# Two-layer modulated trunk with convolution mixers, layer norms and routed experts

A Trainium2 kernel in Tile, and a series of changes to it. Each change is traced through the code, then its result is given.

Each of the two layers multiplies a mixer's output by its weights in `Out.run`, normalises the rows of `X`, routes 512 tokens to 32 experts, and works through the experts in the passes of `PASSES`. Most weights stream through a six-slot `ring` filled on `nc.sync`, while most temporaries share the 21 slots of tag `w2`. Normalised rows are kept as a high part `nh` and a low part `nl`; `gather` multiplies both by one-hot matrices and applies the scale and offset in `maps`. The expert outputs are weighted by `ws` and added back into `X`, by `combine` for every pass but the last. The framework derives slots and semaphores from the tiles each instruction reads and writes.

## The inputs

The reference program's inputs, by name, type and shape:

~~~text
x: float32 [1, 512, 1024]
c: float32 [1, 1024]
ada_w: float32 [2, 1024, 6144]
ada_b: float32 [2, 6144]
a_w_in: float32 [1, 1024, 2048]
a_b_in: float32 [1, 2048]
a_w_dw: float32 [1, 31, 1024]
a_b_dw: float32 [1, 1024]
a_ln_g: float32 [1, 1024]
a_ln_b: float32 [1, 1024]
a_w_out: float32 [1, 1024, 1024]
a_b_out: float32 [1, 1024]
b_w_in: float32 [1, 1024, 3072]
b_w_dw: float32 [1, 3, 1024]
b_w_out: float32 [1, 1024, 1024]
mix_ln_g: float32 [2, 1024]
mix_ln_b: float32 [2, 1024]
ffn_ln_g: float32 [2, 1024]
ffn_ln_b: float32 [2, 1024]
r_w_group: float32 [2, 1024, 4]
r_b_group: float32 [2, 4]
r_w_expert: float32 [2, 1024, 32]
r_b_expert: float32 [2, 32]
e_w_gate: float32 [2, 32, 1024, 512]
e_w_up: float32 [2, 32, 1024, 512]
e_w_down: float32 [2, 32, 512, 1024]
~~~

## The kernel

This version passes the check below. Parts that the changes do not touch are left out, as marked.

~~~python
from collections import deque
from contextlib import ExitStack
from itertools import zip_longest
import concourse.bass as bass
import concourse.tile as tile
from concourse import mybir
from concourse._compat import with_exitstack
F32 = mybir.dt.float32
F32R = mybir.dt.float32r
BF = mybir.dt.bfloat16
I32 = mybir.dt.int32
AF = mybir.ActivationFunctionType
OP = mybir.AluOpType
AX = mybir.AxisListType
ET = mybir.EngineType
D = 1024
SEQ = 512
KD = 8
NQ = 4
DEPTH = 2
NE = 32
NG = 4
CAP = 64
TAPS = 31
ALPHA = (2.0 * DEPTH) ** 0.25
EPS = 1e-5
RING = 6
NW2 = 21
LAST = 4
BIG = 1e30
FAR = 4096.0
PASSES = ((2, 2), (1, 1, 1, 1), (4,), (2, 2), (3, 1), (2, 2), (3, 1), (2, 1, 1), (2, 2), (3, 1), (2, 2), (3, 1),
          (2, 2), (1, 1, 1, 1))
NP = len(PASSES)
SLOTS = [n for p in PASSES for n in p]
FIRST = [sum(len(p) for p in PASSES[:g]) for g in range(NP)]
RANKS = [-2, -1] + [0] * (NE - 2)
for _r, _p in enumerate(sorted(range(2, NE), key=lambda p: (-SLOTS[p], p))):
    RANKS[_p] = _r
STEPS = (0, 1, 1, 1, 1, 1, 1, 0)
SHIFT = ((1, 1), (1, 3), (1, 5), (0, 0))
TAPS_PE = (0, 0, 0, 0, 0, 0, 0, 10)
TAPS_G = (12, 12, 12, 12, 12, 11, 11, 6)
@with_exitstack
def trunk_kernel(ctx: ExitStack, tc: tile.TileContext, x, c, ada_w, ada_b, a_w_in, a_b_in, a_w_dw, a_b_dw,
# ... lines 46 to 49 left out
    sb = ctx.enter_context(tc.tile_pool(name="sb", bufs=1))
    pp = ctx.enter_context(tc.tile_pool(name="pp", bufs=1, space=bass.MemoryType.PSUM))
    ctx.enter_context(tc.manual_schedule())
    V, S, G, PE = nc.vector, nc.scalar, nc.gpsimd, nc.tensor
    def T(shape, dt, tag, bufs=1):
        return sb.tile(shape, dt, name=tag, tag=tag, bufs=bufs)
    def W(shape, dt=F32):
        return sb.tile(shape, dt, name="w2", tag="w2", bufs=NW2)
    def M(shape, dt=F32):
        return sb.tile(shape, dt, name="w4", tag="w4", bufs=4)
    PB = {"a": 4, "b": 2, "c": 2}
    def P(tag, shape=(128, 512)):
        return pp.tile(list(shape), F32, name="p" + tag, tag=tag, bufs=PB[tag])
    def bc(ap, shape):
        return ap.to_broadcast(shape)
    todo, have = deque(), deque()
    state = {"out": 0}
    ids = {}
    def pump(n=RING):
        while todo and state["out"] < n:
            have.append(todo.popleft()())
            state["out"] += 1
    def unit():
        return have.popleft()
    def done(n=1):
        state["out"] -= n
        pump()
    def R(shape):
        return sb.tile(shape, F32, name="ring", tag="ring", bufs=RING)
# ... lines 79 to 110 left out
        def f():
            t = R([128, 4, D])
            nc.sync.dma_start(t, w[h * 512:(h + 1) * 512, :].rearrange("(k p) n -> p k n", p=128))
            return t
# ... lines 115 to 122 left out
    def parts_of_pass(n):
        return [(s, z, h) for h in range(2) for z in range(2) for s in range(n)] + \
               [(s, 2, u) for u in range(2) for s in range(n)]
# ... lines 126 to 142 left out
    def q_ada(i, r):
        return [u_ada(i, r, kp) for kp in range(4)]
# ... lines 145 to 166 left out
    RC = {}
    def prow(E, t, r, ap):
        n = ap.shape[0]
        E.dma_start(rows[t][r:r + n, :], ap)
        return r + n
    r = prow(nc.sync, 0, 0, c.rearrange("o (r p) -> (o r) p", p=128))
    prow(nc.sync, 0, r, ada_b.rearrange("l (r p) -> (l r) p", p=128))
    X = T([128, NQ, D], F32, "X")
# ... lines 175 to 177 left out
    for name, ap in (("b_in", a_b_in), ("b_dw", a_b_dw), ("ln_g", a_ln_g), ("ln_b", a_ln_b), ("b_out", a_b_out),
                     ("mg", mix_ln_g), ("mb", mix_ln_b), ("fg", ffn_ln_g), ("fb", ffn_ln_b)):
        RC[name] = r
        r = prow(nc.sync, 1, r, ap.rearrange("l (r p) -> (l r) p", p=128))
        if name == "b_out":
            pump(2)
    n1 = r
    prow(nc.sync, 2, 0, a_w_dw[0, :16].rearrange("k (r p) -> (k r) p", p=128))
    prow(nc.sync, 3, 0, a_w_dw[0, 16:].rearrange("k (r p) -> (k r) p", p=128))
    prow(nc.sync, 4, 0, b_w_dw[0].rearrange("k (r p) -> (k r) p", p=128))
    pump()
    def half(q, h):
        return X[:, q, h * 512:(h + 1) * 512]
    def load_router(i):
        t = W([128, KD, NG + NE])
        S.dma_start(t[:, :, :NG], r_w_group[i].rearrange("(k p) n -> p k n", p=128))
        S.dma_start(t[:, :, NG:], r_w_expert[i].rearrange("(k p) n -> p k n", p=128))
        return t
    def fold_router(i, rw, aff, off):
        p = P("b")
        for k in range(KD):
            PE.matmul(p[:, :NG + NE], bc(off[:, k:k + 1], [128, 128]), rw[:, k, :], start=k == 0, stop=k == KD - 1)
        def finish():
            V.tensor_add(rb[:, i, :], rb[:, i, :], p[:, :NG + NE])
            V.tensor_mul(rw, rw, bc(aff[:, :, None], [128, KD, NG + NE]))
        return finish
    def by_rows(aff, off):
        p = P("b")
        t = W([8, 2, 128])
        for z, a in enumerate((aff, off)):
            PE.transpose(p[:8, z * 128:(z + 1) * 128], a, ident)
        S.activation(t.rearrange("k z c -> k (z c)"), p[:8, :256], AF.Copy)
        r = T([128, 2, 8], F32, "aff8")
        for z in range(2):
            for k in range(KD):
                S.dma_start(r[16 * k:16 * k + 16, z, :], t[k:k + 1, z, :].rearrange("o (a j) -> o a j", j=8))
        return r[:, 0], r[:, 1]
    IOTA = dict(allow_small_or_imprecise_dtypes=True)
    jp = W([128, 128], I32)
    G.iota(jp, pattern=[[1, 128]], base=0, channel_multiplier=-1)
    ident = T([128, 128], F32, "ident")
    V.tensor_scalar(ident, jp, 0.0, None, op0=OP.is_equal)
    before = T([128, 128], BF, "before")
    V.tensor_scalar(before, jp, 0.0, None, op0=OP.is_gt)
    ones_b = T([128, 128], BF, "ones_b")
    V.memset(ones_b, 1.0)
# ... lines 224 to 230 left out
    U = T([128, KD * SEQ], F32, "RC")
    ut = [U[:, (nb % 4) * 544:(nb % 4) * 544 + TAPS - 1 + SEQ] for nb in range(KD)]
    for nb in range(4):
        G.memset(ut[nb][:, :TAPS - 1], 0.0)
    slot = T([128, 128], F32, "slot")
    G.iota(slot, pattern=[[1, 128]], base=0, channel_multiplier=0, **IOTA)
    rev = T([128, NE], F32, "rev")
    G.iota(rev, pattern=[[-1, NE]], base=NE, channel_multiplier=0, **IOTA)
    lim = T([1, 8], F32, "lim")
    G.iota(lim, pattern=[[CAP, 8]], base=0, channel_multiplier=0, **IOTA)
    ecol = T([NE, 4], F32, "ecol")
    G.iota(ecol[:, 0:1], pattern=[[0, 1]], base=0, channel_multiplier=1, **IOTA)
    V.tensor_scalar(ecol[:, 1:2], ecol[:, 0:1], -1.0, float(NE), op0=OP.mult, op1=OP.add)
    V.tensor_scalar(ecol[:, 2:3], ecol[:, 0:1], 2.0, None, op0=OP.is_ge)
# ... lines 245 to 268 left out
    def columns(t, n, dst):
        p = P("b")
        PE.transpose(p[:, :n], rows[t][:n, :], ident[:n, :n])
        S.activation(dst, p[:, :n], AF.Copy)
    def pcol(name, j, n=1):
        return colP[:, RC[name] + j:RC[name] + j + n]
# ... lines 275 to 280 left out
    class Ada:
        def __init__(self, i, v, tag, n=2):
            self.i, self.v, self.n, self.tag, self.k, self.p = i, v, n, tag, 0, None
        def step(self, n=1):
            for _ in range(n):
                if self.p is None:
                    self.p = P(self.tag, (128, 256 * self.n))
                w = unit()
                c = 256 * self.n
                for kk in range(4 // self.n):
                    for j in range(4):
                        PE.matmul(self.p[32 * j:32 * j + 32, :], cw[:, self.k, :], w[:, kk, j * c:(j + 1) * c],
                                  start=self.k == 0, stop=self.k == KD - 1)
                    self.k += 1
                done()
            return self
        def copy(self):
            self.s = W([128, 256 * self.n])
            S.activation(self.s, self.p, AF.Copy)
            return self
        def finish(self):
            i, s, n = self.i, self.s, 2 * self.n
            q = P(self.tag, (128, 256 * self.n))
            for b in range(n):
                PE.transpose(q[:, b * 128:(b + 1) * 128], s[:, b * 128:(b + 1) * 128], ident)
            o = self.v * 8
            z = slice(o, o + 4 * n)
            V.tensor_add(mods[i][:, z].rearrange("p (j b) -> p b j", b=n),
                         q.rearrange("p (b j r) -> p b j r", b=n, r=32)[:, :, :, 0],
                         colA[:, 8 + i * 48:][:, z].rearrange("p (j b) -> p b j", b=n))
            for v in (1, 2, 4, 5):
                if self.v <= v < self.v + self.n:
                    V.tensor_scalar(mod(i, v), mod(i, v), 1.0, None, op0=OP.add)
    class AdaV(Ada):
        def __init__(self, i, v, tag, room):
            super().__init__(i, v, tag, 1)
            self.acc, self.s = room[:2], room[2][:, :256]
        def step(self):
            w = unit()
            for kk in range(4):
                for h in range(2):
                    src, a = w[:, kk, h * 512:(h + 1) * 512], self.acc[h]
                    if self.k == 0:
                        V.tensor_scalar(a, src, cact[:, :1], None, op0=OP.mult)
                    else:
                        V.scalar_tensor_tensor(a, src, cact[:, self.k:self.k + 1], a, op0=OP.mult, op1=OP.add)
                self.k += 1
            done()
            return self
# ... lines 330 to 336 left out
    class AdaP(AdaV):
        def __init__(self, i, v, tag, room):
            super().__init__(i, v, tag, room)
            self.z, self.w, self.at = room[3:], None, 0
        def step(self, n):
            for j in range(self.at, min(16, self.at + n)):
                if j % 8 == 0:
                    self.w = unit()
                src, a = self.w[:, j % 8 // 2, j % 2 * 512:j % 2 * 512 + 512], self.acc[j % 2]
                z = a if j < 2 else self.z[j % len(self.z)]
                S.activation(z, src, AF.Copy, scale=cact[:, j // 2:j // 2 + 1])
                if j >= 2:
                    G.tensor_add(a, a, z)
                if j % 8 == 7:
                    done()
                self.at = j + 1
    def mod(i, v):
        return mods[i][:, v * 8:v * 8 + 8]
    def affine(g, b, sc, sh):
        a = T([128, KD], F32, "affA", 2)
        o = T([128, KD], F32, "affB", 2)
        V.tensor_mul(a, g, sc)
        V.tensor_mul(o, b, sc)
        V.tensor_add(o, o, sh)
        return a, o
    def row(cols, scale=1.0, tag="b"):
        res = []
        for h in range(2):
            p = P(tag)
            for b in range(4):
                PE.transpose(p[:, b * 128:(b + 1) * 128], bc(cols[:, h * 4 + b:h * 4 + b + 1], [128, 128]), ident)
            res.append(W([128, 512]))
            S.activation(res[h], p, AF.Copy, scale=scale)
        return res
    def split(hi, lo, x, E=None):
        S.activation(hi, x, AF.Copy)
        (E or V).tensor_sub(lo, x, hi.bitcast(F32))
    def mm3(p, ah, al, bh, bl, start, stop):
        PE.matmul(p, ah, bh, start=start, stop=False)
        PE.matmul(p, ah, bl, start=False, stop=False)
        PE.matmul(p, al, bh, start=False, stop=stop)
    def spread(halves, then=None, between=None):
        st = T([128, 2, 6], F32, "bst", 2)
        for h in range(2):
# ... lines 381 to 389 left out
    def invert(mv):
        V.reciprocal(mv[:, 2:3], mv[:, 2:3])
        V.tensor_scalar(mv[:, 3:4], mv[:, 0:1], mv[:, 2:3], -1.0, op0=OP.mult, op1=OP.mult)
    def ln(q, then=None):
        mv = spread([half(q, 0), half(q, 1)], then)
        invert(mv)
        for h in range(2):
            if h:
                V.tensor_scalar(half(q, h), half(q, h), mv[:, 2:3], mv[:, 3:4], op0=OP.mult, op1=OP.add)
            else:
                S.activation(half(q, h), half(q, h), AF.Identity, bias=mv[:, 3:4], scale=mv[:, 2:3])
# ... lines 401 to 416 left out
    def scale_rows(q, a, o):
        for h in range(2):
            G.tensor_mul(half(q, h), half(q, h), a[h])
            G.tensor_add(half(q, h), half(q, h), o[h])
    class Out:
        def __init__(self, grow, inner):
            self.w, self.grow, self.ws, self.u, self.ready = [unit(), unit()], grow, {}, {}, -1
            self.inner = inner
        def fold(self, k):
            self.ws[k] = []
            for h in range(2):
                z = self.w[k // 4][:, k % 4, h * 512:(h + 1) * 512]
                if self.inner:
                    G.tensor_mul(z, z, self.grow[h])
                hi = W([128, 512], F32R)
                S.activation(hi, z, AF.Copy)
                self.ws[k].append((hi, W([128, 512], F32R), z))
        def low(self, k):
            self.ready = k
            for hi, lo, z in self.ws[k]:
# ... lines 437 to 439 left out
        def early(self, k, u):
            t = W([128, 512], F32R), W([128, 512], F32R)
            split(*t, u)
            self.u[k] = t
        def run(self, uT, pre, uh, ul, extra, turn, copies, logits, choose, fill, hook):
            def u(k):
                if k not in self.u:
                    pre(k)
                    S.activation(uh[:, k, :], uT[k // 2][:, k % 2, :], AF.Copy)
            def u_low(k):
                if k not in self.u:
                    V.tensor_sub(ul[:, k, :], uT[k // 2][:, k % 2, :], uh[:, k, :].bitcast(F32))
                    self.u[k] = uh[:, k, :], ul[:, k, :]
            def prod(k, q, halves=(0, 1)):
                qs = slice(q * 128, (q + 1) * 128)
                ukh, ukl = self.u[k]
                for h in halves:
                    mm3(acc[q, h], ukh[:, qs], ukl[:, qs], *self.ws[k][h][:2], start=k == 0, stop=k == KD - 1)
            last = range(KD - LAST, KD)
            u(0)
            if extra:
                self.low(0)
            u_low(0)
            if extra:
                rnd.copy().finish()
                self.fold(1)
            u(1)
            acc = {(q, h): P("bcaa"[q]) for q in range(NQ) for h in range(2)}
            for k in range(KD):
                if k + 1 < KD:
                    if k + 1 > self.ready:
                        self.low(k + 1)
                    u_low(k + 1)
                if k + 2 < KD:
                    self.fold(k + 2)
                    u(k + 2)
                if extra:
                    if k == 0:
                        for q in range(NQ):
                            extra(q)
                if k not in last:
                    for q in range(NQ):
                        prod(k, q)
                if extra:
                    side_ada.step(2)
            for q in range(NQ):
                if q < 3:
                    for k in last:
                        prod(k, q)
                    if q == 2:
                        turn(0)
                else:
                    for h in range(2):
                        for k in last:
                            prod(k, q, (h,))
                        if h == 0:
                            turn(1)
                for h in range(2):
                    t = acc[q, h]
                    if not self.inner:
                        t = W([128, 512])
                        V.tensor_mul(t, acc[q, h], self.grow[h])
                    V.scalar_tensor_tensor(half(q, h), half(q, h), ALPHA, t, op0=OP.mult, op1=OP.add)
                ln(q, (lambda: copies(q - 2)) if q >= 2 else None)
                if q < 3:
                    hook("high", q)
            turn(2)
            copies(2)
            logits(0)
            logits(1)
            hook("low", 0)
            if extra:
                side_ada.s = W([128, 256])
                side_ada.copy()
                done()
            turn(3)
            copies(3)
            hook("high", 3)
            hook("low", 1)
            logits(2)
            logits(3)
            choose()
            fill.step(2)
    xT = [M([128, 2, SEQ]) for _ in range(4)]
    for k in range(KD):
        p = P("a")
        for q in range(NQ):
            PE.transpose(p[:, q * 128:(q + 1) * 128], X[:, q, k * 128:(k + 1) * 128], ident)
        if k % 2:
            S.activation(xT[k // 2][:, k % 2, :], p, AF.Copy)
        else:
            V.tensor_copy(xT[k // 2][:, k % 2, :], p)
    Ada(0, 1, "b", 1).step(2).copy().finish()
    hT = T([128, KD, SEQ], F32, "RB")
    for k in range(KD):
        if k % 3 == 2:
            S.activation(hT[:, k, :], xT[k // 2][:, k % 2, :], AF.Copy, scale=mod(0, 1)[:, k:k + 1])
        else:
            V.tensor_scalar(hT[:, k, :], xT[k // 2][:, k % 2, :], mod(0, 1)[:, k:k + 1], None, op0=OP.mult)
    def columns_of_taps():
        for t, n, dst in ((1, n1, colP), (2, 128, dwc[:, :128]), (3, 120, dwc[:, 128:]), (4, 24, dwb)):
            columns(t, n, dst)
    class Shift:
        def spread(self):
            self.c = W([128, KD, 32])
            V.tensor_copy(self.c, bc(mod(0, 0)[:, :, None], [128, KD, 32]))
        def step(self, w):
            p = P("b", (128, 128))
            for k in range(KD):
                for j in range(4):
                    z = slice(j % 2 * 128, j % 2 * 128 + 128)
                    PE.matmul(p[32 * j:32 * j + 32, :], self.c[:, k, :], w[:, k, j // 2, z],
                              start=k == 0, stop=k == KD - 1)
            self.s = W([128, 128])
            S.activation(self.s, p, AF.Copy)
        def finish(self):
            q = P("b", (128, 128))
            PE.transpose(q, self.s, ident)
            V.tensor_add(shb.rearrange("p (h e) -> p h e", h=2),
                         q.rearrange("p (h e r) -> p h e r", h=2, r=32)[:, :, :, 0],
                         pcol("b_in", 0, 16).rearrange("p (h e) -> p h e", h=2)[:, :, :2])
    uT = [M([128, 2, SEQ]) for _ in range(4)]
    vt = [uT[k // 2][:, k % 2, :] for k in range(KD)]
    def conv(nb):
        u = ut[nb]
        def src(j):
            return u[:, j:j + SEQ], dwc[:, j * 8 + nb:j * 8 + nb + 1]
        ne, ng = TAPS_PE[nb], TAPS_G[nb]
# ... lines 568 to 615 left out
    for nb in range(KD):
# ... lines 617 to 671 left out
        if nb == 5:
            grow = row(mod(0, 2), tag="a")
            gbc = T([128, KD], F32, "gbc")
            V.scalar_tensor_tensor(gbc, pcol("b_out", 0, 8), 1.0 / ALPHA, mod(0, 2), op0=OP.mult, op1=OP.mult)
        if nb == 6:
            gb = row(gbc, tag="a")
    pick = W([128, NQ, 128])
    G.memset(pick, 0.0)
# ... lines 680 to 684 left out
    S.activation(warm, epst, AF.Sqrt)
    aff, off = affine(pcol("mg", 0, 8), pcol("mb", 0, 8), mod(0, 4), mod(0, 3))
    state["out"] += 1
    rnd.step()
    moments(KD - 1)
    fold_rest = fold_router(0, rw, aff, off)
    mm = W([128, 4, 128])
    S.activation(mm[:, 0], pm[:, 0], AF.Square)
    V.tensor_copy(mm[:, 1], pm[:, 0])
    V.tensor_sub(mm[:, 0], pm[:, 1], mm[:, 0])
    S.activation(mm[:, 2], mm[:, 0], AF.Sqrt, bias=epst, scale=1.0)
    S.activation(warm, epst, AF.Silu)
    V.reciprocal(mm[:, 2], mm[:, 2])
    V.scalar_tensor_tensor(mm[:, 3], mm[:, 1], -1.0, mm[:, 2], op0=OP.mult, op1=OP.mult)
    fold_rest()
    maps = by_rows(aff, off)
    res = Out(grow, False)
    room = R([128, 8, 512])
    side_ada = AdaP(1, 1, "c", [room[:, n] for n in range(6)])
    res.fold(0)
    rsb = [P("a") for _ in range(2)]
    for z in range(2):
        for q in range(NQ):
            PE.matmul(rsb[z][:, q * 128:(q + 1) * 128], pick[:, q, :], mm[:, 2 + z], start=True, stop=True)
    rnd.step()
    def add_bias(q):
        for h in range(2):
            G.tensor_add(half(q, h), half(q, h), gb[h])
    def conv_norm(k):
        V.tensor_mul(vt[k], vt[k], rsb[0])
        V.tensor_add(vt[k], vt[k], rsb[1])
        S.activation(vt[k], vt[k], AF.Silu, bias=pcol("ln_b", k), scale=pcol("ln_g", k))
        if k == 0:
            for z in range(2):
# ... lines 719 to 721 left out
                else:
                    S.activation(t, rsb[z], AF.Copy)
                rsb[z] = t
    pre = conv_norm
    for i in range(DEPTH):
        small = W([128, 512])
        def part(o, *shape):
            n = 1
            for d in shape:
# ... lines 731 to 736 left out
        O = T([128, NQ, NE], BF, "r_O")
# ... lines 738 to 741 left out
        def turn(q):
            hr[q] = [P("b", (128, 4, 128)) for _ in range(2)]
            for k in range(KD):
                PE.transpose(hr[q][k // 4][:, k % 4, :], X[:, q, k * 128:(k + 1) * 128], ident)
        def copies(q):
            for h in range(2):
                t = W([128, 4, 128])
                if h and q == NQ - 1:
                    V.tensor_copy(t, hr[q][h])
                else:
                    S.activation(t, hr[q][h], AF.Copy)
                hr[q][h] = t
        def logits(q):
            p = P("a")
            for k in range(KD):
                PE.matmul(p[:, :3 * (NG + NE)].rearrange("p (r n) -> p r n", r=3), hr[q][k // 4][:, k % 4, :],
                          bc(rw[:, k, None, :], [128, 3, NG + NE]), start=k == 0, stop=k == KD - 1)
            V.tensor_add(Lg[:, q, :], p[:, :NG], rb[:, i, :NG])
            V.tensor_add(Ew[:, q, :], p[:, NG:NG + NE], rb[:, i, NG:])
        o1, o2 = W([128, NQ, NE]), W([128, NQ, NE])
        Lg, Ew = part(0, NQ, NG), part(16, NQ, NE)
        El, e1, e2 = [t.rearrange("p q (g e) -> p (q g) e", g=NG) for t in (Ew, o1, o2)]
        Fl = lambda t: t.rearrange("p a b -> p (a b)")
        def first_max(dst, m, src, kk):
            sh = list(src.shape)
            V.tensor_reduce(m, src, axis=AX.X, op=OP.max)
            yield
            V.tensor_tensor(dst, src, bc(m[:, :, None], sh), op=OP.is_equal)
            yield
            V.tensor_mul(dst, dst, bc(rev[:, None, NE - sh[2]:], sh))
            yield
            V.tensor_reduce(kk, dst, axis=AX.X, op=OP.max)
            yield
            V.tensor_tensor(dst, dst, bc(kk[:, :, None], sh), op=OP.is_equal)
        def choose():
            for _ in zip_longest(first_max(e1, Fl(m1), El, Fl(kk)), first_max(go, gm, Lg, kg)):
                pass
            V.scalar_tensor_tensor(Ew, o1, -BIG, Ew, op0=OP.mult, op1=OP.add)
            for _ in first_max(e2, Fl(m2), El, Fl(kk)):
                pass
            V.tensor_add(O, o1, o2)
            V.tensor_mul(by_group(O), by_group(O), bc(go[:, :, :, None], [128, NQ, NG, NE // NG]))
        def by_group(t):
            return t.rearrange("p q (g e) -> p q g e", g=NG)
        def hook(what, q):
            qs = slice(q * 128, (q + 1) * 128)
            hi, lo, x = nh[:, :, qs], nl[:, :, qs], X[:, q, :].rearrange("p (n k) -> p k n", k=KD)
            if what == "high":
                S.activation(hi, x, AF.Copy)
            else:
                V.tensor_sub(lo, x, hi.bitcast(F32))
        res.run(uT, pre, nh, nl, None if i else add_bias, turn, copies, logits, choose, flex, hook)
        cnt = P("b")
        for q in range(NQ):
# ... lines 796 to 800 left out
        for q in range(NQ):
            for j in range(q):
                PE.matmul(pos[:, q, :NE], ones_b, O[:, j, :], start=j == 0, stop=False)
            PE.matmul(pos[:, q, :NE], before, O[:, q, :], start=q == 0, stop=True)
        flex.step(flex.n - 1).copy()
        VW = W([128, 2, NQ, NE])
        V.scalar_tensor_tensor(VW[:, 0], pos[:, :, :NE], FAR, O, op0=OP.add, op1=OP.mult)
        V.tensor_scalar(VW[:, 0], VW[:, 0], -FAR, None, op0=OP.add)
        def hits(dst, e):
            V.tensor_tensor(dst, bc(slot[:, None, :dst.shape[2]], dst.shape), bc(e[:, :, None], dst.shape),
                            op=OP.is_equal)
        def onehot(t, g, at):
            o = s = 0
            while s < len(PASSES[g]):
                n = PASSES[g].count(PASSES[g][s])
                c = 32 * PASSES[g][s]
                e = FIRST[g] + s
                sh = [128, t.shape[1], n, c]
                V.tensor_tensor(t[:, :, o:o + n * c].rearrange("p q (n c) -> p q n c", c=c),
                                bc(slot[:, None, None, :c], sh), bc(at[:, :, e:e + n, None], sh), op=OP.is_equal)
                s += n
                o += n * c
        def pair(Q, at, passes=(0, 1), t=None):
            t = t or [W([128, 2, 256], F32R) for _ in range(2)]
            for h in range(2):
                for j in passes:
                    onehot(t[h][:, :, j * 128:j * 128 + 128], 2 * Q + j, at[:, 2 * h:2 * h + 2])
            return t
        def oh(Q, q, j=None):
            r = ohs[Q][q // 2][:, q % 2, :]
            return r if j is None else r[:, j * 128:j * 128 + 128]
        def xe(Q, k, j=None):
            r = xes[Q][k // 4][:, k % 4, :]
            return r if j is None else r[:, j * 128:j * 128 + 128]
        def gather(Q, k0):
            if k0 == 0:
                xes.append([M([128, 4, 256]) for _ in range(2)])
            p = P("c", (128, 2, 256))
            for k in (k0, k0 + 1):
                for q in range(NQ):
                    for part, src in enumerate((nh, nl)):
                        PE.matmul(p[:, k - k0], src[:, k, q * 128:(q + 1) * 128], oh(Q, q), start=q == 0 and part == 0,
                                  stop=q == NQ - 1 and part == 1)
            affe, offe = maps
            k = k0
            S.activation(xe(Q, k), p[:, 0], AF.Identity, bias=offe[:, k:k + 1], scale=affe[:, k:k + 1])
            k = k0 + 1
            V.tensor_scalar(xe(Q, k), p[:, 1], affe[:, k:k + 1], offe[:, k:k + 1], op0=OP.mult, op1=OP.add)
        xes = []
        ohs = [pair(0, VW[:, 0], (0,))]
        rk = W([NE, 3, NE])
        kc = T([NE, 2], F32, "r_kc")
        V.memset(rk[:, 1, :], 1.0)
        V.scalar_tensor_tensor(rk[:, 0, :], cnt[:NE, :NE], 2.0 * NE, rev[:NE, :], op0=OP.mult, op1=OP.add)
        V.scalar_tensor_tensor(kc[:, 1:2], cntc[:NE, :1], 2.0 * NE, ecol[:, 1:2], op0=OP.mult, op1=OP.add)
        S.activation(kc[:, 0:1], cntc[:NE, :1], AF.Copy)
        V.scalar_tensor_tensor(rk[:, 2, 2:], rk[:, 0, 2:], kc[:, 1:2], rk[:, 1, 2:], op0=OP.is_gt, op1=OP.mult,
                               accum_out=kc[:, 1:2])
        V.tensor_scalar(kc[:, 1:2], kc[:, 1:2], ecol[:, 2:3], ecol[:, 3:4], op0=OP.mult, op1=OP.add)
        perm = rk[:, 0, :]
        V.tensor_scalar(perm, rank, kc[:, 1:2], None, op0=OP.is_equal)
        hook("low", 2)
        def by_expert(z):
            p = P("a")
            for q in range(NQ):
                PE.transpose(p[:NE, q * 128:(q + 1) * 128], VW[:, z, q, :], ident)
            t = W([NE, 512])
            S.activation(t, p[:NE, :], AF.Copy)
            return t
        def by_place(t, tag):
            p = P("a", (128, NQ, 128))
            for q in range(NQ):
                PE.matmul(p[:, q, :NE], t[:, q * 128:(q + 1) * 128], perm, start=True, stop=True)
            d = T([128, NQ, NE], F32, tag)
            V.tensor_copy(d, p[:, :, :NE])
            return d
        def places(t):
            p = P("a", (128, NQ, 128))
            for q in range(NQ):
                PE.matmul(p[:, q, :NE], t[:, q * 128:(q + 1) * 128], perm, start=True, stop=True)
            n = W([128, NQ, NE])
            G.iota(n, pattern=[[128, NQ], [0, NE]], base=0, channel_multiplier=1, **IOTA)
            d = W([128, NQ, 4 * NE], F32R)
            z = d.rearrange("p q (e z) -> p q e z", z=4)
            V.tensor_copy(z[:, :, :, 0], p[:, :, :NE])
            V.tensor_sub(z[:, :, :, 1], p[:, :, :NE], z[:, :, :, 0].bitcast(F32))
            V.tensor_copy(z[:, :, :, 2], n)
            V.tensor_copy(z[:, :, :, 3], n)
            return d
        t = by_expert(0)
        flex.finish()
        if i == 0:
            side_ada.finish()
        Vd = by_place(t, "Vd")
        pair(0, Vd, (1,), ohs[0])
        hook("low", 3)
        pid = P("a")
        PE.matmul(pid[:1, :NE], ecol[:, 0:1], perm, start=True, stop=True)
        PE.matmul(pid[:1, NE:2 * NE], kc[:, 0:1], perm, start=True, stop=True)
        ids[i] = T([1, NE], I32, "ids")
        V.tensor_copy(ids[i], pid[:1, :NE])
        gather(0, 0)
        nbf = W([1, 2, NE, 8])
        V.tensor_tensor(nbf[:, 0], bc(lim[:, None, :], [1, NE, 8]), bc(cap[:, :, None], [1, NE, 8]), op=OP.add)
        V.tensor_tensor(nbf[:, 1], bc(pid[:1, NE:2 * NE, None], [1, NE, 8]), nbf[:, 0], op=OP.is_gt)
        nbi = T([1, NE + 1], I32, "nbi")
        V.tensor_sub(ge, Lg, bc(gm[:, :, None], [128, NQ, NG]))
        S.activation(ge, ge, AF.Exp)
        V.tensor_sub(m2, m2, m1)
        S.activation(m2, m2, AF.Exp)
        V.tensor_reduce(gw, ge, axis=AX.X, op=OP.add)
        V.reciprocal(gw, gw)
        V.tensor_scalar(w1, m2, 1.0, None, op0=OP.add)
        V.reciprocal(w1, w1)
        V.tensor_mul(go, go, bc(gw[:, :, None], [128, NQ, NG]))
        V.tensor_mul(w1, w1, go)
        V.tensor_mul(m2, m2, w1)
        V.tensor_mul(by_group(o1), by_group(o1), bc(w1[:, :, :, None], [128, NQ, NG, NE // NG]))
        V.tensor_mul(by_group(o2), by_group(o2), bc(m2[:, :, :, None], [128, NQ, NG, NE // NG]))
        V.tensor_add(VW[:, 1], o1, o2)
        def counts():
            nbs = W([1, NE + 1])
            V.tensor_reduce(nbs[:, :NE], nbf[:, 1], axis=AX.X, op=OP.add)
            V.tensor_reduce(nbs[:, NE:], nbs[:, :NE], axis=AX.X, op=OP.max)
            V.tensor_copy(nbi, nbs)
        def slots_of(ohq, e, kind, C=None):
            n = len(kind)
            p = P("c")
            for q in range(NQ):
                PE.matmul(p[:, :4 * n], ohq(q), Wd[:, q, 4 * e:4 * e + 4 * n], start=q == 0, stop=q == NQ - 1)
            w = T([128, 10], F32, "ws", 4)
            if n == 1:
                V.tensor_reduce(w[:, 8:9], p[:, :2], axis=AX.X, op=OP.add)
            else:
                V.scalar_tensor_tensor(w[:, :2 * n].rearrange("p (n z) -> p n z", z=2),
                                       p[:, :4 * n].rearrange("p (n z) -> p n z", z=4)[:, :, :2], 1.0,
                                       bc(side[kind][:, :, None], [128, n, 2]), op0=OP.mult, op1=OP.mult,
                                       accum_out=w[:, 8:9])
            V.tensor_copy(w[:, 9:10], p[:, 2:3])
            if C is None:
                C = W([128, 512], F32R)
            for q in range(NQ):
                V.tensor_scalar(C[:, q * 128:(q + 1) * 128], slot, 128.0 * q, w[:, 9:10], op0=OP.add, op1=OP.is_equal)
            return w[:, 8:9], C
        def add_out(q, d, p):
            V.tensor_add(half(q, d), half(q, d), p)
        def combine(pend, j):
            if pend is not None:
                C, ys = pend
                q, d = divmod(j, 2)
                p = P("b")
                for z in range(2):
                    PE.matmul(p, C[:, q * 128:(q + 1) * 128], ys[d][z], start=z == 0, stop=z == 1)
                add_out(q, d, p)
# ... lines 955 to 1006 left out
        def blocks(j):
            return nc.values_load(nbi[:1, j:j + 1], min_val=0, max_val=SEQ // CAP)
# ... lines 1009 to 1023 left out
        def residual(q, tag):
            sums[q] = [P(tag), P(tag)]
            for d in range(2):
                PE.matmul(sums[q][d], ident, half(q, d), start=True, stop=False)
        pend = None
        for g, kind in enumerate(PASSES):
# ... lines 1030 to 1041 left out
            def piece(y):
                while len(tiles) <= y // 2:
                    tiles.append(unit())
                return tiles[y // 2][:, y % 2].rearrange("p (k n) -> p k n", k=4)
            def release(y):
                nonlocal free
                while 2 * free + 2 <= y:
                    done()
                    free += 1
            pgu = [P("a"), P("a")]
            for t in range(2 * KD):
# ... lines 1053 to 1055 left out
                for s, a, b in cols:
                    PE.matmul(pgu[z][a:b, :], xe(Q, k, j)[:, a:b],
                              w[s][:, t % 4, :], start=k == 0,
                              stop=k == KD - 1)
                if t % 4 == 3:
                    release((t // 4 + 1) * ns)
                if g == 1:
                    if t == 1:
                        arow, brow = row(pcol("mg", i * 8, 8), ALPHA), row(pcol("mb", i * 8, 8), ALPHA)
                        for q in range(NQ):
                            scale_rows(q, arow, brow)
                    for item in {7: (0,), 9: (1, 2), 11: (3, 4), 13: (5, 6)}.get(t, ()):
                        combine(pend, item)
                elif t in (4, 8, 12):
                    combine(pend, t // 2 - 2)
                    combine(pend, t // 2 - 1)
                if g == 0:
                    if t in (1, 4, 6):
                        gather(0, {1: 2, 4: 4, 6: 6}[t])
                    elif t == 11:
                        counts()
                        ohs.append(pair(1, Vd))
                if i == 0 and g == NP - 1 and t == 1:
                    nxt_aff = affine(pcol("fg", 0, 8), pcol("fb", 0, 8), mod(1, 1), mod(1, 0))
                if i == DEPTH - 1 and g == NP - 1 and t == 13:
                    arow, brow = row(pcol("fg", i * 8, 8)), row(pcol("fb", i * 8, 8))
                if t == 12 and g:
                    ws, C = slots_of(ohq, FIRST[g], kind)
            hid = W([128, 512])
            S.activation(hid, pgu[0], AF.Silu)
            if g == NP - 1:
                S.activation(warm, epst, AF.Sqrt)
            V.tensor_mul(hid, hid, pgu[1])
            if g > 1:
                combine(pend, 6)
            combine(pend, 7)
            def ahead(n):
                if Q + 1 < NP // 2:
                    gather(Q + 1, 4 * j + 2 * n)
            ahead(0)
            pt = P("b")
            for b in range(4):
                PE.transpose(pt[:, b * 128:(b + 1) * 128], hid.rearrange("p (n f) -> p f n", f=4)[:, b], ident)
            hT = W([128, 512])
            V.tensor_copy(hT, pt)
            ahead(1)
            pd = [P("a"), P("a")]
            for u in range(2):
                last = g == NP - 1 and u == 1
                if last:
                    w = [unit(), unit()]
                    w = [[w[d][:, s] for d in range(2)] for s in range(ns)]
                else:
                    w = [piece((4 + u) * ns + s) for s in range(ns)]
                    w = [[v.rearrange("p (f d) n -> p f d n", d=2)[:, :, d] for d in range(2)] for v in w]
                for x in range(4):
                    f, d = (x % 2, x // 2) if last else (x // 2, x % 2)
                    for s, a, b in cols:
                        PE.matmul(pd[d][a:b, :], hT[:, (2 * u + f) * 128 + a:(2 * u + f) * 128 + b], w[s][d][:, f, :],
                                  start=u + f == 0, stop=u + f == 2)
                    if g == NP - 1 and x % 2 and 2 * u + x // 2 < 2 + i:
                        residual(2 * u + x // 2, ("ba", "bca")[i][2 * u + x // 2])
                if last:
                    done(2)
                else:
                    release((5 + u) * ns)
                if g == 0:
                    if u == 0:
                        GF = row(mod(i, 5))
                        t = by_expert(1)
                        Wd = places(t)
                    else:
                        ws, C = slots_of(ohq, FIRST[g], kind)
            ys = [W([128, 512]) for _ in range(2)]
            for d in range(2):
                V.scalar_tensor_tensor(ys[d], pd[d], ws, GF[d], op0=OP.mult, op1=OP.mult)
            for d in range(2):
                y = W([128, 512], F32R), W([128, 512], F32R)
                split(*y, ys[d])
                ys[d] = y
            pend = (C, ys)
            if j == 1 and Q + 2 < NP // 2:
                ohs.append(pair(Q + 2, Vd))
        if dbg is not None and stop == f"moe{i}":
            for j in range(8):
                combine(pend, j)
            nc.sync.dma_start(dbg.rearrange("(q p) d -> p q d", p=128), X)
            return
        C, ys = pend
        mvs = {}
        def total(q):
            for d in range(2):
                for z in range(2):
                    PE.matmul(sums[q][d], C[:, q * 128:(q + 1) * 128], ys[d][z], start=False, stop=z == 1)
# ... lines 1150 to 1175 left out
        def channels(q):
            ch[q] = to_channels(q, aff, off)
        def parts_of(q):
            qs = slice(q * 128, (q + 1) * 128)
            for h, t in enumerate(ch[q]):
                split(hh[:, 4 * h:4 * h + 4, qs], hl[:, 4 * h:4 * h + 4, qs], t, G)
# ... lines 1182 to 1241 left out
        for nb in range(KD):
            if nb:
                ws = nxt
                pw = [P("a") for _ in range(3)]
                for z in range(3):
                    products(z, slice(0, 512))
                    if nb > 1 and nb % 2 and z < 2:
                        if z:
                            rnd.finish()
                        else:
                            rnd.copy()
# ... lines 1253 to 1265 left out
            if nb == 1:
                arow, brow = row(pcol("fg", 0, 8), tag="b"), row(pcol("fb", 0, 8), tag="b")
                for q in range(NQ):
                    scale_rows(q, arow, brow)
            if nb == 3:
                grow = row(mod(1, 2), tag="c")
            if nb == KD - 2:
                rw = load_router(1)
            if nb == KD - 1:
                aff, off = affine(pcol("mg", 8, 8), pcol("mb", 8, 8), mod(1, 4), mod(1, 3))
                fold_router(1, rw, aff, off)()
                maps = by_rows(aff, off)
                res = Out(grow, True)
                for k in range(2):
                    res.fold(k)
                    res.low(k)
                    res.early(k, uT[0][:, k, :])
            sg = W([128, 512])
            S.activation(sg, pw[0], AF.Copy)
            u = W([128, SEQ])
            V.tensor_mul(u, sg, pw[1])
            t = W([128, 512])
            V.tensor_scalar(t, u, dwb[:, 16 + nb:17 + nb], None, op0=OP.mult)
            for j in (1, 2):
                V.scalar_tensor_tensor(t[:, j:], u[:, :SEQ - j], dwb[:, (2 - j) * 8 + nb:(2 - j) * 8 + nb + 1], t[:, j:],
                                       op0=OP.mult, op1=OP.add)
            V.tensor_mul(uT[nb // 2][:, nb % 2, :], t, pw[2])
        pre = lambda k: None
_INS = ['x', 'c', 'ada_w', 'ada_b', 'a_w_in', 'a_b_in', 'a_w_dw', 'a_b_dw', 'a_ln_g', 'a_ln_b', 'a_w_out', 'a_b_out',
        'b_w_in', 'b_w_dw', 'b_w_out', 'mix_ln_g', 'mix_ln_b', 'ffn_ln_g', 'ffn_ln_b', 'r_w_group', 'r_b_group',
        'r_w_expert', 'r_b_expert', 'e_w_gate', 'e_w_up', 'e_w_down']
_OUTS = [((1, 512, 1024), 'float32')]
def kernel(**inputs):
# ... lines 1299 to 1305 left out
    for name in _INS:
        a = _np.ascontiguousarray(inputs[name])
        arrays[f"in_{name}_dram"] = a
        args.append(nc.dram_tensor(f"in_{name}_dram", a.shape, _mybir.dt.from_np(a.dtype), kind="ExternalInput").ap())
    for i, (shape, dtype) in enumerate(_OUTS):
        dt = _mybir.dt.from_np(_np.dtype(dtype))
        args.append(nc.dram_tensor(f"out_{i}_dram", shape, dt, kind="ExternalOutput").ap())
# ... lines 1313 to 1318 left out
~~~

## The check

Each version is built for the chip and then run in the instruction-level simulator with its race detector on. The run must end, and the outputs must be finite and agree with the reference within bounds. A version can fail by a data race (a PSUM bank conflict among them), a semaphore race, a deadlock, NaN or inf, wrong values, a read of memory that it has not written, or a refusal by the build. The simulator fills memory that was never written with NaN and refuses most reads of bytes that still belong to an earlier tile. Tile gives a tile its slot at its first write; tiles of one tag take their slots in the order in which the code first writes them, while other ready work may be reordered; a deadlock over slots is found when the kernel is built.

## Change 1, to the kernel above

~~~diff
--- before.py
+++ after.py
@@ -202,16 +202,26 @@
             V.tensor_mul(rw, rw, bc(aff[:, :, None], [128, KD, NG + NE]))
         return finish
     def by_rows(aff, off):
-        p = P("b")
-        t = W([8, 2, 128])
+        u, spread8 = W([128, 512]), W([128, KD, 2, 8])
+        t8, div8, m8, mod8 = u[:, :240], u[:, 240:480], u[:, 480:481], u[:, 488:496]
+        G.iota(t8, pattern=[[-8, 240]], base=8 * 112, channel_multiplier=1, **IOTA)
+        V.tensor_scalar(div8, t8, 0.0, None, op0=OP.is_ge)
+        V.scalar_tensor_tensor(div8, t8, 8.0, div8, op0=OP.is_lt, op1=OP.mult)
+        V.tensor_mul(t8, t8, div8)
+        V.tensor_reduce(m8, t8, axis=AX.X, op=OP.add)
+        V.tensor_scalar(mod8, slot[:, :8], m8, None, op0=OP.is_equal)
         for z, a in enumerate((aff, off)):
-            PE.transpose(p[:8, z * 128:(z + 1) * 128], a, ident)
-        S.activation(t.rearrange("k z c -> k (z c)"), p[:8, :256], AF.Copy)
-        r = T([128, 2, 8], F32, "aff8")
-        for z in range(2):
+            V.tensor_tensor(spread8[:, :, z], bc(a[:, :, None], [128, KD, 8]), bc(mod8[:, None, :], [128, KD, 8]),
+                            op=OP.mult)
+        def finish():
+            p = P("b")
             for k in range(KD):
-                S.dma_start(r[16 * k:16 * k + 16, z, :], t[k:k + 1, z, :].rearrange("o (a j) -> o a j", j=8))
-        return r[:, 0], r[:, 1]
+                PE.matmul(p[:, :16], div8[:, 112 - 16 * k:240 - 16 * k], spread8[:, k].rearrange("p z j -> p (z j)"),
+                          start=k == 0, stop=k == KD - 1)
+            r = T([128, 2, 8], F32, "aff8")
+            S.activation(r.rearrange("p z j -> p (z j)"), p[:, :16], AF.Copy)
+            return r
+        return finish
     IOTA = dict(allow_small_or_imprecise_dtypes=True)
     jp = W([128, 128], I32)
     G.iota(jp, pattern=[[1, 128]], base=0, channel_multiplier=-1)
@@ -482,6 +492,8 @@
                         prod(k, q)
                 if extra:
                     side_ada.step(2)
+                if k == 2:
+                    hook("map")
             for q in range(NQ):
                 if q < 3:
                     for k in last:
@@ -516,6 +528,7 @@
             copies(3)
             hook("high", 3)
             hook("low", 1)
+            hook("low", 2)
             logits(2)
             logits(3)
             choose()
@@ -697,7 +710,6 @@
     V.reciprocal(mm[:, 2], mm[:, 2])
     V.scalar_tensor_tensor(mm[:, 3], mm[:, 1], -1.0, mm[:, 2], op0=OP.mult, op1=OP.mult)
     fold_rest()
-    maps = by_rows(aff, off)
     res = Out(grow, False)
     room = R([128, 8, 512])
     side_ada = AdaP(1, 1, "c", [room[:, n] for n in range(6)])
@@ -783,7 +795,11 @@
             V.tensor_mul(by_group(O), by_group(O), bc(go[:, :, :, None], [128, NQ, NG, NE // NG]))
         def by_group(t):
             return t.rearrange("p q (g e) -> p q g e", g=NG)
-        def hook(what, q):
+        later = {}
+        def hook(what, q=0):
+            if what == "map":
+                later["map"] = by_rows(aff, off)
+                return
             qs = slice(q * 128, (q + 1) * 128)
             hi, lo, x = nh[:, :, qs], nl[:, :, qs], X[:, q, :].rearrange("p (n k) -> p k n", k=KD)
             if what == "high":
@@ -859,7 +875,7 @@
         V.tensor_scalar(kc[:, 1:2], kc[:, 1:2], ecol[:, 2:3], ecol[:, 3:4], op0=OP.mult, op1=OP.add)
         perm = rk[:, 0, :]
         V.tensor_scalar(perm, rank, kc[:, 1:2], None, op0=OP.is_equal)
-        hook("low", 2)
+        hook("low", 3)
         def by_expert(z):
             p = P("a")
             for q in range(NQ):
@@ -888,17 +904,18 @@
             V.tensor_copy(z[:, :, :, 3], n)
             return d
         t = by_expert(0)
-        flex.finish()
-        if i == 0:
-            side_ada.finish()
+        r = later["map"]()
+        maps = r[:, 0], r[:, 1]
         Vd = by_place(t, "Vd")
         pair(0, Vd, (1,), ohs[0])
-        hook("low", 3)
         pid = P("a")
         PE.matmul(pid[:1, :NE], ecol[:, 0:1], perm, start=True, stop=True)
         PE.matmul(pid[:1, NE:2 * NE], kc[:, 0:1], perm, start=True, stop=True)
         ids[i] = T([1, NE], I32, "ids")
         V.tensor_copy(ids[i], pid[:1, :NE])
+        flex.finish()
+        if i == 0:
+            side_ada.finish()
         gather(0, 0)
         nbf = W([1, 2, NE, 8])
         V.tensor_tensor(nbf[:, 0], bc(lim[:, None, :], [1, NE, 8]), bc(cap[:, :, None], [1, NE, 8]), op=OP.add)
@@ -1274,7 +1291,6 @@
             if nb == KD - 1:
                 aff, off = affine(pcol("mg", 8, 8), pcol("mb", 8, 8), mod(1, 4), mod(1, 3))
                 fold_router(1, rw, aff, off)()
-                maps = by_rows(aff, off)
                 res = Out(grow, True)
                 for k in range(2):
                     res.fold(k)
~~~

The change replaces the transpose and row DMAs of `by_rows` with masks and a matmul in a deferred `finish`, starts it from `hook("map")` inside `run`, and reorders the `low` hooks and Ada finishes. Two things are to be checked: whether `w2` has enough slots while `u` and `spread8` stay live until `finish`, and whether the `div8` windows place `aff` and `off` in the rows `gather` expects.

`fold(k)` makes four `w2` tiles, a `hi` and a `lo` per half, which `prod(k, q)` reads. With `LAST = 4`, the products of k = 4 to 7 come after the k loop, so around `low(7)` 16 tiles are wanted at once. `grow` keeps 2 for the evacuation, `rw` keeps 1 until `logits`, and `hook("map")` at k = 2 has added `u` and `spread8`. With `cw`, kept for `flex.step`, that is 22 against `NW2 = 21`; the last `lo` of `low(7)` is the 22nd. The first evacuation's `t = W([128, 512])` comes after it.

None can leave. The Trainium skill (TensorE: Matmul & The Clock Gate) states that matmuls complete in program order. The 16 are freed only after `prod(k, 3)`, which stands behind `prod(7, 0)`, a reader of that `lo`, and behind `turn(0)`, which needs rows evacuated through `t`. `u` and `spread8` wait for `finish`, called after `run`.

`div8` is 1 where column minus 112 equals p // 8, so window k puts channel 128k + 8a + j in row 16k + a, as `gather` expects. The slots close a circle regardless.

Verdict: it deadlocks.

Result: the version deadlocked.

~~~text
DeadlockException: Deadlock detected!
Tile w2_1643 (needed by I-1653, InstTensorTensor from kernel.py::447) is waiting for a slot of tag 'w2' (without tag= or offset=, a tile's tag is its name) of pool 'sb' (bufs=21); all of that tag's slots are held by w2_1052, w2_1059, w2_1094, w2_1526, w2_1528, w2_1529, w2_1531, w2_1564, w2_1565, w2_1577, w2_1579, w2_1580, w2_1582, w2_1621, w2_1623, w2_1624, w2_1626, w2_1638, w2_1640, w2_1641, w2_233.
Tile ring_1666 (needed by I-1667, InstDMACopy from kernel.py::131) is waiting for a slot of tag 'ring' (without tag= or offset=, a tile's tag is its name) of pool 'sb' (bufs=6); all of that tag's slots are held by ring_1354, ring_1387, ring_1522, ring_1615, ring_1654, ring_945.
If the tiles on a line above must be live at the same time, raise bufs= for their tag or give some of them another tag.
[cut]
~~~

## Change 2, to the kernel above

~~~diff
--- before.py
+++ after.py
@@ -899,6 +899,9 @@
         PE.matmul(pid[:1, NE:2 * NE], kc[:, 0:1], perm, start=True, stop=True)
         ids[i] = T([1, NE], I32, "ids")
         V.tensor_copy(ids[i], pid[:1, :NE])
+        flex.finish()
+        if i == 0:
+            side_ada.finish()
         gather(0, 0)
         nbf = W([1, 2, NE, 8])
         V.tensor_tensor(nbf[:, 0], bc(lim[:, None, :], [1, NE, 8]), bc(cap[:, :, None], [1, NE, 8]), op=OP.add)
@@ -1274,7 +1277,6 @@
             if nb == KD - 1:
                 aff, off = affine(pcol("mg", 8, 8), pcol("mb", 8, 8), mod(1, 4), mod(1, 3))
                 fold_router(1, rw, aff, off)()
-                maps = by_rows(aff, off)
                 res = Out(grow, True)
                 for k in range(2):
                     res.fold(k)
~~~

The change adds a second call of `flex.finish()` and, in the first layer, `side_ada.finish()` before `gather(0, 0)`, and removes the `by_rows` call at `nb == KD - 1`. Two things are to be checked: whether running each `finish` twice leaves `mods` as one run would, and whether `maps` holds the second layer's `aff` and `off` when that layer's `gather` reads it.

`Ada.finish` transposes `self.s`, writes `mods[i][:, z]` with `V.tensor_add` of the transposed values and `colA`, and then adds 1.0 to those of v in (1, 2, 4, 5) that it covers. Nothing in it alters `self.s` or `colA`. A second call therefore overwrites the slice before adding 1.0 again, and `mods` ends as after one call. This place holds.

`gather` takes `affe, offe = maps`. With the line at `nb == KD - 1` gone, the one remaining printed assignment is `maps = by_rows(aff, off)` after `fold_rest()`, built from `pcol("mg", 0, 8)`, `mod(0, 4)` and `mod(0, 3)`. At `nb == KD - 1` the names `aff` and `off` are rebound to the second layer's affine and folded into its router, but `r` is not refilled. No second tile of `aff8` is made, so the old values stay readable.

In the second layer every `xe(Q, k)` is thus the gathered row times the first layer's scale plus its offset. The tokens are routed by the new affine, yet the experts see inputs of the wrong one; the output is finite and wrong.

Verdict: it gives wrong values.

Result: the version gave wrong values.

~~~text
output 0 (1, 512, 1024): relative error 8.389e-02 (under 2e-2 is asked for); farthest at (0, 425, 242): 2.746609687805176 for 5.933365821838379
~~~

## Change 3, to the kernel above

~~~diff
--- before.py
+++ after.py
@@ -203,14 +203,15 @@
         return finish
     def by_rows(aff, off):
         p = P("b")
-        t = W([8, 2, 128])
+        t = W([8, 256])
         for z, a in enumerate((aff, off)):
             PE.transpose(p[:8, z * 128:(z + 1) * 128], a, ident)
-        S.activation(t.rearrange("k z c -> k (z c)"), p[:8, :256], AF.Copy)
+        S.activation(t.rearrange("k (a z j) -> k z a j", z=2, j=8),
+                     p[:8, :256].rearrange("k (z a j) -> k z a j", z=2, j=8), AF.Copy)
         r = T([128, 2, 8], F32, "aff8")
-        for z in range(2):
-            for k in range(KD):
-                S.dma_start(r[16 * k:16 * k + 16, z, :], t[k:k + 1, z, :].rearrange("o (a j) -> o a j", j=8))
+        for k in range(KD):
+            nc.sync.dma_start(r[16 * k:16 * k + 16].rearrange("p z j -> p (z j)"),
+                              t[k:k + 1, :].rearrange("o (a y) -> o a y", y=16))
         return r[:, 0], r[:, 1]
     IOTA = dict(allow_small_or_imprecise_dtypes=True)
     jp = W([128, 128], I32)
~~~

The change interleaves the scale and offset rows in `t` during the copy out of PSUM, and fills `r` with eight DMAs on `nc.sync` instead of sixteen on `S`. Two things are to be checked: whether the permuted `t` gives each row of `r` the same values as before, and whether no load ahead of these DMAs on `nc.sync` waits for work that needs `maps`.

In PSUM, `p[k, 128z + 8a + j]` holds `aff` (z = 0) or `off` (z = 1) of channel 128k + 8a + j. Both views of the activation run over (z, a, j), so the value goes to column 16a + 8z + j of `t[k]`. DMA k cuts that row into 16 runs of `y=16`; run a lands in row 16k + a of `r`, where flat column 8z + j is `[z, j]`. The removed lines sent `t[k, z, 8a + j]` to that same element. Eight times 16 rows cover all 128 partitions.

On `nc.sync` the printed loads ahead that can wait for a slot are ring loads. `pump` issues one only while `state["out"]` is below `RING = 6`, and the printed `done()` calls stand after the reads of the tile given back. Such a load waits for readers written earlier in the code. In the printed lines `maps` is read in `gather` alone, and a layer's gathers are written after its `by_rows`. Expert ids come from `pid`, a product with `perm`. The second layer's `r` waits for first-layer gathers, also earlier. Every wait points backward, so none depends on these DMAs.

Verdict: it passes the check.

Result: the version passed the check.

## Change 4, to the kernel above

~~~diff
--- before.py
+++ after.py
@@ -202,16 +202,26 @@
             V.tensor_mul(rw, rw, bc(aff[:, :, None], [128, KD, NG + NE]))
         return finish
     def by_rows(aff, off):
-        p = P("b")
-        t = W([8, 2, 128])
+        u, spread8 = W([128, 512]), W([128, KD, 2, 8])
+        t8, div8, m8, mod8 = u[:, :240], u[:, 240:480], u[:, 480:481], u[:, 488:496]
+        G.iota(t8, pattern=[[-8, 240]], base=8 * 112, channel_multiplier=1, **IOTA)
+        V.tensor_scalar(div8, t8, 0.0, None, op0=OP.is_ge)
+        V.scalar_tensor_tensor(div8, t8, 8.0, div8, op0=OP.is_lt, op1=OP.mult)
+        V.tensor_mul(t8, t8, div8)
+        V.tensor_reduce(m8, t8, axis=AX.X, op=OP.add)
+        V.tensor_scalar(mod8, slot[:, :8], m8, None, op0=OP.is_equal)
         for z, a in enumerate((aff, off)):
-            PE.transpose(p[:8, z * 128:(z + 1) * 128], a, ident)
-        S.activation(t.rearrange("k z c -> k (z c)"), p[:8, :256], AF.Copy)
-        r = T([128, 2, 8], F32, "aff8")
-        for z in range(2):
+            V.tensor_tensor(spread8[:, :, z], bc(a[:, :, None], [128, KD, 8]), bc(mod8[:, None, :], [128, KD, 8]),
+                            op=OP.mult)
+        def finish():
+            p = P("b")
             for k in range(KD):
-                S.dma_start(r[16 * k:16 * k + 16, z, :], t[k:k + 1, z, :].rearrange("o (a j) -> o a j", j=8))
-        return r[:, 0], r[:, 1]
+                PE.matmul(p[:, :16], div8[:, 112 - 16 * k:240 - 16 * k], spread8[:, k].rearrange("p z j -> p (z j)"),
+                          start=k == 0, stop=k == KD - 1)
+            r = T([128, 2, 8], F32, "aff8")
+            S.activation(r.rearrange("p z j -> p (z j)"), p[:, :16], AF.Copy)
+            return r
+        return finish
     IOTA = dict(allow_small_or_imprecise_dtypes=True)
     jp = W([128, 128], I32)
     G.iota(jp, pattern=[[1, 128]], base=0, channel_multiplier=-1)
@@ -482,6 +492,8 @@
                         prod(k, q)
                 if extra:
                     side_ada.step(2)
+                if k == 2:
+                    hook("map")
             for q in range(NQ):
                 if q < 3:
                     for k in last:
@@ -516,6 +528,7 @@
             copies(3)
             hook("high", 3)
             hook("low", 1)
+            hook("low", 2)
             logits(2)
             logits(3)
             choose()
@@ -783,7 +796,11 @@
             V.tensor_mul(by_group(O), by_group(O), bc(go[:, :, :, None], [128, NQ, NG, NE // NG]))
         def by_group(t):
             return t.rearrange("p q (g e) -> p q g e", g=NG)
-        def hook(what, q):
+        later = {}
+        def hook(what, q=0):
+            if what == "map":
+                later["map"] = by_rows(aff, off)
+                return
             qs = slice(q * 128, (q + 1) * 128)
             hi, lo, x = nh[:, :, qs], nl[:, :, qs], X[:, q, :].rearrange("p (n k) -> p k n", k=KD)
             if what == "high":
@@ -859,7 +876,7 @@
         V.tensor_scalar(kc[:, 1:2], kc[:, 1:2], ecol[:, 2:3], ecol[:, 3:4], op0=OP.mult, op1=OP.add)
         perm = rk[:, 0, :]
         V.tensor_scalar(perm, rank, kc[:, 1:2], None, op0=OP.is_equal)
-        hook("low", 2)
+        hook("low", 3)
         def by_expert(z):
             p = P("a")
             for q in range(NQ):
@@ -888,17 +905,18 @@
             V.tensor_copy(z[:, :, :, 3], n)
             return d
         t = by_expert(0)
-        flex.finish()
-        if i == 0:
-            side_ada.finish()
+        r = later["map"]()
+        maps = r[:, 0], r[:, 1]
         Vd = by_place(t, "Vd")
         pair(0, Vd, (1,), ohs[0])
-        hook("low", 3)
         pid = P("a")
         PE.matmul(pid[:1, :NE], ecol[:, 0:1], perm, start=True, stop=True)
         PE.matmul(pid[:1, NE:2 * NE], kc[:, 0:1], perm, start=True, stop=True)
         ids[i] = T([1, NE], I32, "ids")
         V.tensor_copy(ids[i], pid[:1, :NE])
+        flex.finish()
+        if i == 0:
+            side_ada.finish()
         gather(0, 0)
         nbf = W([1, 2, NE, 8])
         V.tensor_tensor(nbf[:, 0], bc(lim[:, None, :], [1, NE, 8]), bc(cap[:, :, None], [1, NE, 8]), op=OP.add)
@@ -1274,7 +1292,6 @@
             if nb == KD - 1:
                 aff, off = affine(pcol("mg", 8, 8), pcol("mb", 8, 8), mod(1, 4), mod(1, 3))
                 fold_router(1, rw, aff, off)()
-                maps = by_rows(aff, off)
                 res = Out(grow, True)
                 for k in range(2):
                     res.fold(k)
~~~

The change rebuilds `by_rows` from masks and a deferred matmul, starts it from `hook("map")`, reorders the `low` hooks and Ada finishes, and keeps the first layer's earlier `by_rows` call. Two things are to be checked: whether that earlier call's result and tiles are harmless to every later reader of `maps`, and whether `w2` has enough slots while the hook's `u` and `spread8` await `finish`.

The kept `maps = by_rows(aff, off)` now binds the function `finish`, which nobody calls. In the printed lines `maps` is unpacked only in `gather`, after `maps = r[:, 0], r[:, 1]` has rebound it. The early call's `u` and `spread8` are last touched by its own `V.tensor_tensor` lines, so their slots return before the k loop. That call is harmless.

`hook("map")` at k = 2 takes two more `w2` slots, freed only by the matmuls in `later["map"]()`, after `run`. In `run`, `LAST = 4` delays the products of k = 4 to 7, and `fold` makes four tiles for each: 16. `grow` holds 2 and `rw` 1. With `cw`, kept for `flex.step`, and the hook's 2 that is 22 against `NW2 = 21`; the last `lo` of `low(7)` is the one refused.

The 16 are freed after `prod(k, 3)`. The tensor engine reaches it behind `prod(7, 0)`, which reads that `lo`, and `turn(0)`, which reads rows evacuated through `t`. The hook's pair waits for code beyond all of these. Each slot waits on another, a deadlock at build.

Verdict: it deadlocks.

Result: the version deadlocked.

~~~text
DeadlockException: Deadlock detected!
Tile w2_1653 (needed by I-1663, InstTensorTensor from kernel.py::447) is waiting for a slot of tag 'w2' (without tag= or offset=, a tile's tag is its name) of pool 'sb' (bufs=21); all of that tag's slots are held by w2_1052, w2_1059, w2_1094, w2_1536, w2_1538, w2_1539, w2_1541, w2_1574, w2_1575, w2_1587, w2_1589, w2_1590, w2_1592, w2_1631, w2_1633, w2_1634, w2_1636, w2_1648, w2_1650, w2_1651, w2_233.
Tile ring_1676 (needed by I-1677, InstDMACopy from kernel.py::131) is waiting for a slot of tag 'ring' (without tag= or offset=, a tile's tag is its name) of pool 'sb' (bufs=6); all of that tag's slots are held by ring_1364, ring_1397, ring_1532, ring_1625, ring_1664, ring_945.
If the tiles on a line above must be live at the same time, raise bufs= for their tag or give some of them another tag.
[cut]
~~~
